# Attention: order of the row-reciprocal transpose and the value matmuls on the tensor engine

A Trainium2 kernel in raw Bass, reviewed for correctness before it was run.

## The reference

~~~python
import jax, jax.numpy as jnp
from jax import lax
import numpy as np
D_MODEL = 1024
BATCH = 1
SEQ = 2048
DEPTH = 1
DEC_BATCH = 1
DEC_SEQ = 32
PAST_LEN = 128
CHUNK = 64
QBLK = 128
MIX_WIDTH = D_MODEL
MLA_HEADS = 8
MLA_NOPE = 64
MLA_ROPE = 32
MLA_V = 64
Q_LORA = 384
KV_LORA = 256
ROPE_BASE = 10000.0
MLA_OUT = MLA_HEADS * MLA_V
MLA_IN = Q_LORA + KV_LORA + MLA_ROPE
MLA_SCALE = (MLA_NOPE + MLA_ROPE) ** -0.5
RWKV_HEADS = 8
RWKV_N = 64
RWKV_DIM = RWKV_HEADS * RWKV_N
DECAY_LORA = 64
AAA_LORA = 64
GATE_LORA = 128
RWKV_IN = 3 * RWKV_DIM + DECAY_LORA + AAA_LORA + GATE_LORA
IN_WIDTH = MLA_IN + RWKV_IN
N_GROUPS = 4
EXPERTS_PER_GROUP = 8
N_EXPERTS = N_GROUPS * EXPERTS_PER_GROUP
TOP_K = 2
D_EXPERT = 256
MOE_BLK = 256
LN_EPS = 1e-5
RMS_EPS = 1e-6
GN_EPS = 64e-5
NEG_INF = -1e30
DN_ALPHA = (2 * DEPTH) ** 0.25
DN_BETA = (8 * DEPTH) ** -0.25
kernel_name = "hybrid_mla_rwkv7_hmoe_stream_step"
F32 = jnp.float32
def rms_norm(x, g):
    xf = x.astype(F32)
    y = xf * lax.rsqrt(jnp.mean(xf * xf, -1, keepdims=True) + RMS_EPS)
    return (y * g.astype(F32)).astype(x.dtype)
def layer_norm(x, g, b):
    xf = x.astype(F32)
    xc = xf - jnp.mean(xf, -1, keepdims=True)
    var = jnp.mean(xc * xc, -1, keepdims=True)
    return (xc * lax.rsqrt(var + LN_EPS) * g.astype(F32) + b.astype(F32)).astype(x.dtype)
def rope_tables(pos):
    inv = ROPE_BASE ** (-jnp.arange(0, MLA_ROPE, 2, dtype=F32) / MLA_ROPE)
    ang = pos.astype(F32)[:, None] * inv[None, :]
    return jnp.cos(ang), jnp.sin(ang)
def apply_rope(x, cos, sin):
    half = MLA_ROPE // 2
    xf = x.astype(F32)
    x1, x2 = xf[..., :half], xf[..., half:]
    return jnp.concatenate([x1 * cos - x2 * sin, x1 * sin + x2 * cos], -1).astype(x.dtype)
def chunk_mask(qpos, kpos):
    return (kpos // CHUNK)[None, :] <= (qpos // CHUNK)[:, None]
def mla_block_attend(qn, qp, kn, kp, v, qpos, kpos):
    s = jnp.einsum('bqhd,bkhd->bhqk', qn, kn) + jnp.einsum('bqhr,bkr->bhqk', qp, kp)
    s = jnp.where(chunk_mask(qpos, kpos), s.astype(F32) * MLA_SCALE, NEG_INF)
    p = jax.nn.softmax(s, axis=-1).astype(v.dtype)
    return jnp.einsum('bhqk,bkhd->bqhd', p, v)
def mla_prompt(q_nope, q_pe, ckv, kpe, w_ukv, pos):
    kv = jnp.einsum('bsl,lhe->bshe', ckv, w_ukv)
    k_nope, v = kv[..., :MLA_NOPE], kv[..., MLA_NOPE:]
    outs = []
    for i in range(q_nope.shape[1] // QBLK):
        lo, hi = i * QBLK, (i + 1) * QBLK
        outs.append(mla_block_attend(q_nope[:, lo:hi], q_pe[:, lo:hi], k_nope[:, :hi], kpe[:, :hi],
                                     v[:, :hi], pos[lo:hi], pos[:hi]))
    return jnp.concatenate(outs, axis=1)
def mla_sample(q_nope, q_pe, ckv, kpe, past_ckv, past_kpe, w_ukv, pos):
    ckv_all = jnp.concatenate([past_ckv.astype(ckv.dtype), ckv], axis=1)
    kpe_all = jnp.concatenate([past_kpe.astype(kpe.dtype), kpe], axis=1)
    kpos = jnp.arange(ckv_all.shape[1], dtype=jnp.int32)
    w_uk, w_uv = w_ukv[..., :MLA_NOPE], w_ukv[..., MLA_NOPE:]
    q_lat = jnp.einsum('bqhd,lhd->bqhl', q_nope, w_uk)
    s = jnp.einsum('bqhl,bkl->bhqk', q_lat, ckv_all) + jnp.einsum('bqhr,bkr->bhqk', q_pe, kpe_all)
    s = jnp.where(chunk_mask(pos, kpos), s.astype(F32) * MLA_SCALE, NEG_INF)
    p = jax.nn.softmax(s, axis=-1).astype(ckv_all.dtype)
    o_lat = jnp.einsum('bhqk,bkl->bqhl', p, ckv_all)
    return jnp.einsum('bqhl,lhd->bqhd', o_lat, w_uv)
def wkv_scan(r, w, k, v, a, b, s0):
    def step(s, inp):
        rt, wt, kt, vt, at, bt = inp
        sa = jnp.einsum('bhij,bhj->bhi', s, at)
        s = s * wt[:, :, None, :] + sa[..., None] * bt[:, :, None, :] + vt[..., None] * kt[:, :, None, :]
        return s, jnp.einsum('bhij,bhj->bhi', s, rt)
    xs = tuple(jnp.moveaxis(t.astype(F32), 1, 0) for t in (r, w, k, v, a, b))
    s_fin, y = lax.scan(step, s0.astype(F32), xs, unroll=8)
    return s_fin, jnp.moveaxis(y, 0, 1)
def rwkv7_mixer(pr, wkv0, shift0, mu_shift, w0, w2, a0, a2, g2, k_k, k_a, r_k, lnx_g, lnx_b):
    B, S, _ = pr.shape
    prev = jnp.concatenate([shift0[:, None, :].astype(pr.dtype), pr[:, :-1]], axis=1)
    u = pr + mu_shift * (prev - pr)
    o1, o2, o3 = RWKV_DIM, 2 * RWKV_DIM, 3 * RWKV_DIM
    o4, o5 = o3 + DECAY_LORA, o3 + DECAY_LORA + AAA_LORA
    r, k, v = u[..., :o1], u[..., o1:o2], u[..., o2:o3]
    w_lo, a_lo, g_lo = u[..., o3:o4], u[..., o4:o5], u[..., o5:]
    wl = (w0 + jnp.tanh(w_lo) @ w2).astype(F32)
    decay = jnp.exp(-jnp.exp(-jax.nn.softplus(-wl) - 0.5))
    a = jax.nn.sigmoid((a0 + a_lo @ a2).astype(F32))
    g = jax.nn.sigmoid(g_lo) @ g2
    hs = (B, S, RWKV_HEADS, RWKV_N)
    kf = k.astype(F32)
    kk = (kf * k_k).reshape(hs)
    kk = kk / jnp.maximum(jnp.sqrt(jnp.sum(kk * kk, -1, keepdims=True)), 1e-12)
    kh = (kf * (1.0 + (a - 1.0) * k_a)).reshape(hs)
    rf = r.astype(F32).reshape(hs)
    vh = v.astype(F32).reshape(hs)
    s_fin, y = wkv_scan(rf, decay.reshape(hs), kh, vh, -kk, kk * a.reshape(hs), wkv0)
    yc = y - jnp.mean(y, -1, keepdims=True)
    y = yc * lax.rsqrt(jnp.mean(yc * yc, -1, keepdims=True) + GN_EPS)
    y = y.reshape(B, S, RWKV_DIM) * lnx_g + lnx_b
    bonus = jnp.sum(rf * kh * r_k, -1, keepdims=True) * vh
    y = y + bonus.reshape(B, S, RWKV_DIM)
    return (y * g.astype(F32)).astype(pr.dtype), s_fin
def token_mixers(x, pos0, past_ckv, past_kpe, wkv0, shift0, mix_w):
    (w_in, q_norm_g, kv_norm_g, w_uq, w_ukv, mu_shift, w0, w2, a0, a2, g2,
     k_k, k_a, r_k, lnx_g, lnx_b, w_o) = mix_w
    B, S, _ = x.shape
    proj = jnp.einsum('bsd,de->bse', x, w_in)
    c_q = proj[..., :Q_LORA]
    c_kv = proj[..., Q_LORA:Q_LORA + KV_LORA]
    k_pe = proj[..., Q_LORA + KV_LORA:MLA_IN]
    pr = proj[..., MLA_IN:]
    q = jnp.einsum('bsl,lhe->bshe', rms_norm(c_q, q_norm_g), w_uq)
    ckv = rms_norm(c_kv, kv_norm_g)
    pos = pos0 + jnp.arange(S, dtype=jnp.int32)
    cos, sin = rope_tables(pos)
    q_nope = q[..., :MLA_NOPE]
    q_pe = apply_rope(q[..., MLA_NOPE:], cos[:, None, :], sin[:, None, :])
    kpe = apply_rope(k_pe, cos, sin)
    if past_ckv is None:
        attn = mla_prompt(q_nope, q_pe, ckv, kpe, w_ukv, pos)
    else:
        attn = mla_sample(q_nope, q_pe, ckv, kpe, past_ckv, past_kpe, w_ukv, pos)
    rw, wkv_fin = rwkv7_mixer(pr, wkv0, shift0, mu_shift, w0, w2, a0, a2, g2,
                              k_k, k_a, r_k, lnx_g, lnx_b)
    mixed = jnp.concatenate([attn.reshape(B, S, MLA_OUT).astype(x.dtype), rw], axis=-1)
    out = jnp.einsum('bsm,md->bsd', mixed, w_o)
    return out, ckv, kpe, wkv_fin, pr[:, -1]
def hier_moe(h, moe_w):
    w_gr, b_gr, w_er, b_er, w_eg, w_eu, w_ed = moe_w
    T, D = h.shape
    g_logits = (h @ w_gr + b_gr).astype(F32)
    g_prob = jax.nn.softmax(g_logits, -1)
    grp = jnp.argmax(g_logits, -1).astype(jnp.int32)
    p_grp = jnp.take_along_axis(g_prob, grp[:, None], axis=-1)
    e_logits = (h @ w_er + b_er).astype(F32).reshape(T, N_GROUPS, EXPERTS_PER_GROUP)
    e_in = jnp.take_along_axis(e_logits, grp[:, None, None], axis=1)[:, 0]
    top_p, top_i = lax.top_k(jax.nn.softmax(e_in, -1), TOP_K)
    gate = top_p / jnp.sum(top_p, -1, keepdims=True) * p_grp
    expert = grp[:, None] * EXPERTS_PER_GROUP + top_i.astype(jnp.int32)
    A = T * TOP_K
    flat_e = expert.reshape(A)
    order = jnp.argsort(flat_e)
    e_sorted = flat_e[order]
    tok = order // TOP_K
    counts = jnp.zeros((N_EXPERTS,), jnp.int32).at[flat_e].add(1)
    blocks_per_e = (counts + MOE_BLK - 1) // MOE_BLK
    blk_end = jnp.cumsum(blocks_per_e)
    blk_start = blk_end - blocks_per_e
    row_start = jnp.cumsum(counts) - counts
    dest = blk_start[e_sorted] * MOE_BLK + (jnp.arange(A, dtype=jnp.int32) - row_start[e_sorted])
    n_blk = -(-A // MOE_BLK) + N_EXPERTS
    block_e = jnp.minimum(jnp.searchsorted(blk_end, jnp.arange(n_blk, dtype=jnp.int32), side='right'),
                          N_EXPERTS - 1)
    xs = jnp.zeros((n_blk * MOE_BLK, D), h.dtype).at[dest].set(h[tok])
    def run_block(args):
        xb, e = args
        return (jax.nn.silu(xb @ w_eg[e]) * (xb @ w_eu[e])) @ w_ed[e]
    ys = lax.map(run_block, (xs.reshape(n_blk, MOE_BLK, D), block_e)).reshape(n_blk * MOE_BLK, D)
    y_a = ys[dest] * gate.reshape(A)[order][:, None].astype(h.dtype)
    return jnp.zeros((T, D), h.dtype).at[tok].add(y_a)
def trunk_layer(x, pos0, past_ckv, past_kpe, wkv0, shift0, mix_w, moe_w, ln1_g, ln1_b, ln2_g, ln2_b):
    m, ckv, kpe, wkv, sh = token_mixers(x, pos0, past_ckv, past_kpe, wkv0, shift0, mix_w)
    h = layer_norm(DN_ALPHA * x + m, ln1_g, ln1_b)
    B, S, D = h.shape
    f = hier_moe(h.reshape(B * S, D), moe_w).reshape(B, S, D)
    y = layer_norm(DN_ALPHA * h + f, ln2_g, ln2_b)
    return y, ckv, kpe, wkv, sh
def setup_inputs(seed: int = 0) -> dict:
    key = jax.random.key(seed)
    ks = iter(jax.random.split(key, 48))
    def nrm(shape, scale):
        return jax.random.normal(next(ks), shape, F32) * scale
    def unif(shape, lo, hi):
        return jax.random.uniform(next(ks), shape, F32, lo, hi)
    L = DEPTH
    return {
        "x_prompt": nrm((BATCH, SEQ, D_MODEL), 1.0),
        "x_sample": nrm((DEC_BATCH, DEC_SEQ, D_MODEL), 1.0),
        "cache_ckv": nrm((L, DEC_BATCH, PAST_LEN, KV_LORA), 1.0),
        "cache_kpe": nrm((L, DEC_BATCH, PAST_LEN, MLA_ROPE), 1.0),
        "state_wkv": nrm((L, DEC_BATCH, RWKV_HEADS, RWKV_N, RWKV_N), 0.3),
        "state_shift": nrm((L, DEC_BATCH, RWKV_IN), 1.0),
        "w_in": nrm((L, D_MODEL, IN_WIDTH), D_MODEL ** -0.5),
        "q_norm_g": 1.0 + nrm((L, Q_LORA), 0.05),
        "kv_norm_g": 1.0 + nrm((L, KV_LORA), 0.05),
        "w_uq": nrm((L, Q_LORA, MLA_HEADS, MLA_NOPE + MLA_ROPE), Q_LORA ** -0.5),
        "w_ukv": nrm((L, KV_LORA, MLA_HEADS, MLA_NOPE + MLA_V), KV_LORA ** -0.5),
        "mu_shift": unif((L, RWKV_IN), 0.0, 1.0),
        "w0": unif((L, RWKV_DIM), -6.0, -1.5),
        "w2": nrm((L, DECAY_LORA, RWKV_DIM), 0.5 * DECAY_LORA ** -0.5),
        "a0": nrm((L, RWKV_DIM), 0.5),
        "a2": nrm((L, AAA_LORA, RWKV_DIM), AAA_LORA ** -0.5),
        "g2": nrm((L, GATE_LORA, RWKV_DIM), GATE_LORA ** -0.5),
        "k_k": 0.85 + nrm((L, RWKV_DIM), 0.05),
        "k_a": 1.0 + nrm((L, RWKV_DIM), 0.05),
        "r_k": nrm((L, RWKV_HEADS, RWKV_N), 0.1),
        "lnx_g": 1.0 + nrm((L, RWKV_DIM), 0.05),
        "lnx_b": nrm((L, RWKV_DIM), 0.01),
        "w_o": nrm((L, MIX_WIDTH, D_MODEL), MIX_WIDTH ** -0.5 * DN_BETA),
        "ln1_g": 1.0 + nrm((L, D_MODEL), 0.05),
        "ln1_b": nrm((L, D_MODEL), 0.01),
        "w_gr": nrm((L, D_MODEL, N_GROUPS), D_MODEL ** -0.5),
        "b_gr": nrm((L, N_GROUPS), 0.01),
        "w_er": nrm((L, D_MODEL, N_EXPERTS), D_MODEL ** -0.5),
        "b_er": nrm((L, N_EXPERTS), 0.01),
        "w_eg": nrm((L, N_EXPERTS, D_MODEL, D_EXPERT), D_MODEL ** -0.5),
        "w_eu": nrm((L, N_EXPERTS, D_MODEL, D_EXPERT), D_MODEL ** -0.5),
        "w_ed": nrm((L, N_EXPERTS, D_EXPERT, D_MODEL), D_EXPERT ** -0.5 * DN_BETA),
        "ln2_g": 1.0 + nrm((L, D_MODEL), 0.05),
        "ln2_b": nrm((L, D_MODEL), 0.01),
    }
def reference(x_prompt, x_sample, cache_ckv, cache_kpe, state_wkv, state_shift,
              w_in, q_norm_g, kv_norm_g, w_uq, w_ukv, mu_shift, w0, w2, a0, a2, g2,
              k_k, k_a, r_k, lnx_g, lnx_b, w_o, ln1_g, ln1_b,
              w_gr, b_gr, w_er, b_er, w_eg, w_eu, w_ed, ln2_g, ln2_b):
    B = x_prompt.shape[0]
    past = cache_ckv.shape[2]
    hp, hs = x_prompt, x_sample
    p_ckv, p_kpe, p_wkv, p_sh = [], [], [], []
    s_ckv, s_kpe, s_wkv, s_sh = [], [], [], []
    for l in range(DEPTH):
        mix_w = (w_in[l], q_norm_g[l], kv_norm_g[l], w_uq[l], w_ukv[l], mu_shift[l], w0[l], w2[l],
                 a0[l], a2[l], g2[l], k_k[l], k_a[l], r_k[l], lnx_g[l], lnx_b[l], w_o[l])
        moe_w = (w_gr[l], b_gr[l], w_er[l], b_er[l], w_eg[l], w_eu[l], w_ed[l])
        wkv_zero = jnp.zeros((B, RWKV_HEADS, RWKV_N, RWKV_N), F32)
        sh_zero = jnp.zeros((B, RWKV_IN), hp.dtype)
        hp, c1, k1, w1_, s1 = trunk_layer(hp, 0, None, None, wkv_zero, sh_zero, mix_w, moe_w,
                                          ln1_g[l], ln1_b[l], ln2_g[l], ln2_b[l])
        hs, c2, k2, w2_, s2 = trunk_layer(hs, past, cache_ckv[l], cache_kpe[l], state_wkv[l],
                                          state_shift[l], mix_w, moe_w,
                                          ln1_g[l], ln1_b[l], ln2_g[l], ln2_b[l])
        p_ckv.append(c1); p_kpe.append(k1); p_wkv.append(w1_); p_sh.append(s1)
        s_ckv.append(c2); s_kpe.append(k2); s_wkv.append(w2_); s_sh.append(s2)
    return (hp, hs,
            jnp.stack(p_ckv), jnp.stack(p_kpe), jnp.stack(p_wkv), jnp.stack(p_sh),
            jnp.stack(s_ckv), jnp.stack(s_kpe), jnp.stack(s_wkv), jnp.stack(s_sh))
_drawn_inputs = setup_inputs
def setup_inputs(seed=0):
    import zlib
    import numpy as np
    out = dict(_drawn_inputs(seed))
    spreads = {}
    factors = {'q_norm_g': 4.84,
     'lnx_g': 3.332,
     'lnx_b': 21.748,
     'ln1_b': 3.813,
     'b_gr': 8.0,
     'b_er': 15.241,
     'ln2_b': 5.682}
    for name, (base, spread) in spreads.items():
        noise = np.random.default_rng([zlib.crc32(name.encode()), seed]).standard_normal(out[name].shape)
        drawn = base * np.exp(spread * noise) if base else spread * noise
        out[name] = __import__('jax').numpy.asarray(drawn.astype(out[name].dtype))
    for name, factor in factors.items():
        out[name] = (out[name] * factor).astype(out[name].dtype)
    return out
~~~

## The kernel before

This version passed the check below.

Parts that the change does not touch are left out, as marked.

~~~python
from contextlib import ExitStack
import numpy as np
import concourse.bass as bass
from concourse import mybir
F32 = mybir.dt.float32
I32 = mybir.dt.int32
ALU = mybir.AluOpType
ACT = mybir.ActivationFunctionType
AX = mybir.AxisListType
P = 128
D = 1024
SEQ, DEC, PAST = 2048, 32, 128
NT = SEQ // P + 1
TOK = NT * P
H = 8
NOPE, ROPE, VD = 64, 32, 64
QK = NOPE + ROPE
QL, KVL = 384, 256
CQ, CKV = QL // P, KVL // P
NPR = 14
WCOL = QL + KVL + NPR * P + 2 * ROPE
PE_COL = QL + KVL + NPR * P
KC = D // P
NG, EPG, FE = 4, 8, 256
NE = NG * EPG
NR = NG + NE
ASSIGN = 2 * (SEQ + DEC)
NBLK = (ASSIGN + NE * (P - 1)) // P
SLOTS = 4
ROUTE_GAP = 22
ALPHA = 2.0 ** 0.25
SCALE = float(QK) ** -0.5
LN_EPS, RMS_EPS, GN_EPS = 1e-5, 1e-6, 64e-5
LOGW = float(np.exp(-0.5))
LEVELS = 6
PE_ORDER = ("acaaabacaaabaaabaaaaaaaaaaaaaaaabbbbaabaabaaababbbababababab"
            "aaabaabaababbbbbbb")
ACT_ORDER = "bbbcbbbcbabbabbababcaaaabbabbbb"
VEC_ORDER = "cbbbbbbbbcabbbbcbbabbbbcbbbbbbbbbababababbabbbbbbaab"
SP_ORDER = "bcbbaabaabaacaab"
SP_ORDER = "bbcaabbbacaaaaab"
LAST_PE_ORDER = "cbc" + "b" * 8 + "ddd" + "bdbdb" + "bd" * 7 + "bddbdbdbdbddbdbb"
LAST_ACT_ORDER = "bbbcbbbcbbbbbbbcdbddddbbbbb"
LAST_VEC_ORDER = "cbbbbbbbbcbbbbcbbbbbbcbbbbbbbbbbbbbbbbbbbddbdddb"
STEPS = {
# ... lines 46 to 123 left out
class Steps:
    def __init__(self, nc, ctx, name, names=None):
        self.sem = ctx.enter_context(nc.semaphore(name))
        self.name, self.names, self.seen = name, STEPS.get(name, ()) if names is None else names, 0
        self.per = len(self.names)
    def mark(self, ins, name):
        assert self.names[self.seen] == name, (self.name, self.seen, name)
# ... lines 131 to 137 left out
class Dmas:
    def __init__(self, nc, ctx, name, n, start=0):
        self.sem = nc.alloc_semaphore(name) if ctx is None else ctx.enter_context(nc.semaphore(name))
# ... lines 141 to 145 left out
class Turn:
# ... lines 147 to 149 left out
    def ahead(self, *values):
        for counts, name, turn in values if not isinstance(self.i, int) else ():
            v = counts.done(self.i + turn, name) if name else counts.done(self.i + turn)
            reg = self.eng.alloc_register(f"v{len(self.known)}_{counts.sem.name}")
            self.eng.reg_mov(reg, v)
            self.known[counts.sem.name, name, turn] = reg
# ... lines 156 to 245 left out
def first_of_attention(nc):
    KT = SEQ // P + 2
# ... lines 248 to 290 left out
def mixer(nc, io, scr):
    KT = SEQ // P + 2
    ahead = scr["first_of_attention"] = first_of_attention(nc)
    with ExitStack() as ctx:
        def sb(name, shape, dt=F32):
            return ctx.enter_context(nc.sbuf_tensor("mx_" + name, shape, dt))
        bank = [ctx.enter_context(nc.psum_tensor(f"mx_bank{b}", [P, 512], F32)) for b in range(8)]
# ... lines 298 to 349 left out
        AR = sb("AR", [P, 4, 2, 2, 64])
        vt = sb("vt", [P, 8, VD])
        BB = sb("BB", [P, 8, 2, 64])
        U, RB = BB[:, :, 0, :], BB[:, :, 1, :]
        MK = sb("MK", [P, 8, 2, 64])
        L, T = (sb(name, [P, 8, 64]) for name in "LT")
        Z = sb("Z", [P, 8, 32])
        Gs, SA = sb("Gs", [P, 8, VD]), sb("SA", [P, 8, VD])
        bt, kt = sb("bt", [P, 8, 64]), sb("kt", [P, 8, 64])
        S = sb("S", [P, 4, VD])
# ... lines 360 to 369 left out
        A = {n: Steps(nc, ctx, "project_" + n) for n in ("tensor", "vector", "scalar")}
        B = {n: Steps(nc, ctx, "rwkv_" + n) for n in ("tensor", "vector", "scalar", "gpsimd")}
# ... lines 372 to 375 left out
        w_queries, ident_in = (ctx.enter_context(nc.semaphore("mx_" + n)) for n in ("w_queries", "ident_in"))
        w_part = [ctx.enter_context(nc.semaphore(f"mx_w_part{k}")) for k in range(4)]
        w_latent = [ctx.enter_context(nc.semaphore(f"mx_w_latent{k}")) for k in range(CQ + CKV)]
        w_rope = ctx.enter_context(nc.semaphore("mx_w_rope"))
        setup = ctx.enter_context(nc.semaphore("mx_setup"))
        passed = ctx.enter_context(nc.semaphore("mx_passed"))
        kv_made, k_kept, v_kept = (ctx.enter_context(nc.semaphore("mx_" + n)) for n in ("kv_made", "k_kept", "v_kept"))
        first_x, first_xT = (ctx.enter_context(nc.semaphore("mx_first_" + n)) for n in ("x", "xT"))
        biases = ctx.enter_context(nc.semaphore("mx_biases"))
        selected = ctx.enter_context(nc.semaphore("mx_selected"))
# ... lines 386 to 396 left out
        GROUPS = ((3, 0, 12, 14), (1, 1, 4, 8), (0, 0, 0, 4), (2, 1, 8, 12))
# ... lines 398 to 1092 left out
                    mask = mask.unsqueeze(1).to_broadcast([P, 8, mask.shape[1], mask.shape[2]])
                    t.w(ten, f"Z{lev}")
                    t.mark(v.tensor_tensor(Z[:].rearrange("p h (k b) -> p h k b", b=2 ** lev), view(bank[5]), mask, ALU.mult), f"Z{lev}")
                    yield
                    t.w(ten, f"U{lev}")
                    o = odd(U, lev)
                    do(v.tensor_tensor(o, view(bank[6]), o, ALU.add), f"U{lev}")
                    if lev < LEVELS - 1:
                        t.mark(v.transpose(T[:], U), f"T{lev}")
                    yield
                def added(c):
                    return b8[6][:, 4 * c:4 * c + 4, :]
                t.w(ten, "state_add0")
                do(v.tensor_tensor(S[:], added(0), Sp[:, 0:4, :], ALU.add), "half_sum")
                t.mark(v.tensor_tensor(Sp[:, 4:8, :], S[:], bc(over[:], VD), ALU.mult), "state_mid1")
                yield
                t.w(ten, "state_add1")
                do(v.tensor_tensor(S[:], added(1), Sp[:, 4:8, :], ALU.add), "state_sum")
                do(v.tensor_tensor(S[:], S[:], ep[:, :, 1, 64:65].to_broadcast([P, 4, VD]), ALU.mult), "state")
            def heads_out(t):
                do = t.do
                t.w(oten, "y_mean")
                do(v.tensor_tensor(ys[:], ys[:], b4[4], ALU.subtract), "y_centred")
                yield
                t.w(oact, "y_root")
                do(v.reciprocal(yq[:], yq[:]), "y_rs")
                yield
                do(v.tensor_tensor(ys[:], ys[:], yq[:], ALU.mult), "y_normed")
                yield
                t.w(oact, "y_gain")
                do(v.tensor_tensor(ys[:], ys[:], bon[:], ALU.add), "y_bonus")
                t.w(act, "g_kept")
                do(v.tensor_tensor(ys[:], ys[:], gk[:], ALU.mult), "gated")
            def first_pair(t):
                if t.i < NT - 1:
                    return
                for n in range(5):
                    v.wait_ge(kv_made, n + 6)
                    k = min(4, KT - 4 * n)
                    v.tensor_copy(ahead.tiles["vals"][:, 4 * n:4 * n + k, :],
                                  bank[(n + 1) % 4][:, 0:k * P].rearrange("p (a n) -> p a n", a=k)).then_inc(v_kept, 1)
                    yield
            layered(v, NT, (("a", 0, avec, project), ("b", 1, vec, rwkv), ("c", 2, ovec, heads_out), ("d", 1, None, first_pair)),
                    VEC_ORDER, LAST_VEC_ORDER)
def transposed_out(scr):
    return scr["attn"].rearrange("t n -> (t n)").rearrange("(n t) -> n t", t=TOK)
def attention(nc, io, scr):
    KT = SEQ // P + 2
    attnT = transposed_out(scr)
    AHEAD, SB, TB = 4, 5, 2
    LAG = 3
    NP, NPT = 4, 14
    BURST = 3
    def groups(j):
        if j == NT - 1:
            return [(KT - 2, 2, DEC)]
        return [(k, min(4, j + 1 - k), P) for k in range(0, j + 1, 4)]
    chunks = [(j, h, g) for j in range(NT) for h in range(2) for g in range(len(groups(j)))]
    count = len(chunks)
    place = {c: n for n, c in enumerate(chunks)}
    def width(n):
        j, h, g = chunks[n]
        k0, k, last = groups(j)[g]
        return (k - 1) * P + last, g == len(groups(j)) - 1 and j < NT - 1
    def ends(n):
        return n == count - 1 or chunks[n + 1][:2] != chunks[n][:2]
    pairs = [(j, g, s) for j in range(NT) for g in range(len(groups(j))) for s in range(groups(j)[g][1])]
    share, row_end = {}, {}
    step, free = 0, 0
    for i, (j, g, s) in enumerate(pairs):
        step = max(step, place[j, 1, g] + LAG, free)
        while share.get(step, 0) == BURST:
            step += 1
        share[step] = share.get(step, 0) + 1
        if i + 1 == len(pairs) or pairs[i + 1][0] != j:
            row_end[step] = j
            free = step + 2
    steps = max(max(share) + 1, count)
    last_use = {n: max(m for m in range(count) if m % NP == n % NP) for n in range(NP)}
    def in_order(ahead, before, at, after):
        names = [x for n in range(min(AHEAD, count)) for x in ahead(n)]
        for n in range(steps):
            names += ahead(n + AHEAD) if n + AHEAD < count else []
            names += before(n) + (at(n) if n < count else []) + after(n)
        return names
    def none(n):
        return []
    def pv_names(n):
        first = sum(share.get(m, 0) for m in range(n))
        out = []
        for j, g, s in pairs[first:first + share.get(n, 0)]:
            if s == groups(j)[g][1] - 1:
                out.append(f"PV{j}_{g}")
        return out + ([f"recT{row_end[n]}"] if n in row_end else [])
    def max_names(n):
        j, h, g = chunks[n]
        return [f"max{n}"] + ([f"rowmax{j}_{h}", f"negmax{j}_{h}"] if ends(n) else [])
    def sum_names(n):
        if n < LAG - 1 or n - LAG + 1 >= count or not ends(n - LAG + 1):
            return []
        j, h, g = chunks[n - LAG + 1]
        return [f"sum{j}_{h}", f"sum_rec{j}_{h}", f"rec_wide{j}_{h}"]
    def out_names(n):
        return [f"out_{row_end[n - 1]}"] if n - 1 in row_end else []
    KV = [f"K{n}" for n in range(5)]
    VV = [f"V{n}" for n in range(5)]
    ten_names = KV + VV + in_order(lambda n: [f"S{n}"], pv_names, lambda n: [f"PT{n}"], none)
    vec_names = VV + in_order(max_names, lambda n: sum_names(n) + out_names(n), lambda n: [f"PT{n}"], none)
    vec_names += out_names(steps)
    act_names = KV + [x for n in range(steps + 1) for x in
                      ([f"exp{n}"] if n < count else []) + ([f"rec{row_end[n - 1]}"] if n - 1 in row_end else [])]
    pol_names = [f"corner{n}" for n in range(count) if width(n)[1]]
    with ExitStack() as ctx:
        def sb(name, shape, dt=F32):
            return ctx.enter_context(nc.sbuf_tensor("at_" + name, shape, dt))
        bank = [ctx.enter_context(nc.psum_tensor(f"at_bank{b}", [P, 512], F32)) for b in range(8)]
        given = scr["first_of_attention"]
        fence = ctx.enter_context(nc.sbuf_tensor("at_fence", [P, given.bytes // 4], F32))
        lat, w, ident = (given.tiles[n] for n in ("lat", "w", "at_ident"))
        kT, qT = ([given.tiles[f"{n}{h}"] for h in range(2)] for n in ("kT", "qT"))
        latents, w_in, q_in = given.latents, given.w_in, given.q_in
        ahead = scr["first_of_router"] = first_of_router(nc)
        vals = given.tiles["vals"]
        mx = sb("mx", [P, 5])
        nm = sb("nm", [P, NT, 2])
        nms = sb("nms", [P, NT, 2])
        sums = sb("sums", [P, NT, 2, 5])
        total = sb("total", [P, 1])
        rec = sb("rec", [P, 1])
        ones = sb("ones", [P, 64])
        wide = sb("wide", [P, 2, 64])
        recb = sb("recb", [P, P])
        zero = sb("zero", [P, 64])
        PQ = sb("PQ", [P, NP, 4 * P])
        PT = sb("PT", [P, NPT, 4, P])
        o_sb = sb("o_sb", [P, NT, P])
        ten, vec, act, pol = (Steps(nc, ctx, "attention_" + n, names) for n, names in (
            ("tensor", ten_names), ("vector", vec_names), ("scalar", act_names), ("gpsimd", pol_names)))
        setup = ctx.enter_context(nc.semaphore("at_setup"))
        o_out = Dmas(nc, ctx, "at_o_out", 1, 1)
        block = ctx.enter_context(nc.Block())
        turns = H // 2
        last_out = f"out_{NT - 1}"
        def given_ahead(eng, own, names):
            assert own.seen == 0 and list(own.names[:len(names)]) == list(names)
            eng.sem_inc(own.sem, len(names))
            own.seen = len(names)
        def keys(h):
            return slice(0, QK) if h == 0 else slice(0, P)
        @block.sync
        def _(sp):
            sp.sem_inc(o_out.sem, 16)
            put, go = ahead.tiles, ahead.consts.go
            for name in ("w_o", "w_r"):
                go(sp.dma_start(put[name][:], io[name].rearrange("p (a n) -> p a n", a=KC)))
            go(sp.dma_start(put["rows"][:], io["ln1"].rearrange("(o a) n -> o a n", o=1).to_broadcast([P, 2, D])))
            go(sp.dma_start(put["small"][:], io["small"].to_broadcast([P, NR + NG + EPG])))
            go(sp.dma_start(put["ro_ident"][:], io["ident"]))
            go(sp.dma_start(put["eps"][:, 0:1], io["eps"]))
            go(sp.dma_start(put["vcol"][:, 0:NT], io["vcol"]))
            ahead.mix_in.go(sp.dma_start(put["mix_r"][:], scr["rwT"].rearrange("(c p) n -> p c n", p=P)[:, :, 0:P]))
            ahead.x_in.go(sp.dma_start(put["ro_x"][:], io["x"][0]))
            last_scores = f"S{count - 1}"
            def loads(t, woven_in):
                t.ahead((ten, "V4", -1), (ten, last_scores, -1))
                i = t.i if isinstance(t.i, int) else sp.snap(t.i)
                heads = [bass.ds(2 * t.i + h if isinstance(t.i, int) else sp.snap(t.i * 2 + h), 1) for h in range(2)]
                yield
                if isinstance(t.i, int) and t.i == 0:
                    return
                t.w0(ten, "V4")
                load_pair_weights(sp, io, given, heads)
                t.w0(ten, last_scores)
                load_pair_queries(sp, scr, given, heads)
            def stores(t, woven_in):
                t.ahead((vec, last_out, 0))
                rows = bass.ds(t.i * P if isinstance(t.i, int) else sp.snap(t.i * P), P)
                yield
                t.w(vec, last_out)
                o_out.go(sp.dma_start(attnT[rows, :], o_sb[:].rearrange("p a n -> p (a n)")))
            woven(sp, turns, None, None, loads, stores, "abab")
            sp.wait_ge(o_out.sem, o_out.done(turns - 1))
        @block.gpsimd
        def _(g):
            g.memset(sums[:], 0.0).then_inc(setup, 1)
            g.memset(mx[:], -3e38).then_inc(setup, 1)
            g.memset(zero[:], 0.0).then_inc(setup, 1)
# ... lines 1280 to 1292 left out
        def _(a):
            a.wait_ge(setup, 4)
            def turn(t):
# ... lines 1296 to 1302 left out
                for n in range(steps + 1):
                    if n < count:
# ... lines 1305 to 1311 left out
                        b = bank[n % SB]
                        full = wd - 64 if corner else wd
                        ins = a.activation(PQ[:, n % NP, 0:full], b[:, 0:full], ACT.Exp, bias=bias, scale=SCALE,
                                           accum_out=sums[:, j, h, 1 + gi:2 + gi])
                        if corner:
                            ins = a.activation(PQ[64:P, n % NP, full:wd], b[64:P, full:wd], ACT.Exp, bias=bias[64:P],
                                               scale=SCALE, accum_out=sums[64:P, j, h, 0:1])
                        t.mark(ins, f"exp{n}")
                    if n - 1 in row_end:
                        j = row_end[n - 1]
                        t.w(ten, f"recT{j}")
                        if j > 0:
                            t.w(vec, f"out_{j - 1}")
                        else:
                            t.w0(vec, last_out)
                        t.mark(a.activation(recb[:], bank[7][:, P:2 * P], ACT.Copy), f"rec{j}")
            engine_loop(a, act, turns, turn)
        @block.tensor
        def _(pe):
            pe.wait_ge(latents.sem, latents.done(0))
            pe.wait_ge(setup, 4)
            def scores(t, n):
                j, h, gi = chunks[n]
                k0 = groups(j)[gi][0]
                wd, _ = width(n)
                if n >= SB:
                    t.w(act, f"exp{n - SB}")
                t.mark(pe.matmul(bank[n % SB][:, 0:wd], qT[h][keys(h), j * P:(j + 1) * P],
                                 kT[h][keys(h), k0 * P:k0 * P + wd], start=True, stop=True), f"S{n}")
            def transposes(t, n):
                wd, corner = width(n)
                t.w(act, f"exp{n}")
                if n >= TB:
                    t.w(vec, f"PT{n - TB}")
                if corner:
                    t.w(pol, f"corner{n}")
                for c in range(0, wd, P):
                    rows = min(P, wd - c)
                    ins = pe.transpose(bank[SB + n % TB][0:rows, c:c + P], PQ[:, n % NP, c:c + rows], ident[:, :])
                t.mark(ins, f"PT{n}")
            def values(t):
                for j in range(NT):
                    gs = groups(j)
                    for gi, (k0, k, last) in enumerate(gs):
                        m0, m1 = place[j, 0, gi], place[j, 1, gi]
                        t.w(vec, f"PT{m1}")
                        if gi == 0:
                            if j > 0:
                                t.w(vec, f"out_{j - 1}")
                            else:
                                t.w0(vec, last_out)
                        for s in range(k):
                            rows = last if s == k - 1 else P
                            end = gi == len(gs) - 1 and s == k - 1
                            for h, m in ((0, m0), (1, m1)):
                                ins = pe.matmul(bank[7][64 * h:64 * h + 64, 0:P], vals[0:rows, k0 + s, 64 * h:64 * h + 64],
                                                PT[0:rows, m % NPT, s, :], start=(gi == 0 and s == 0), stop=end)
                            if s == k - 1:
                                t.mark(ins, f"PV{j}_{gi}")
                            yield
            def row_rec(t, j):
                t.w(vec, f"rec_wide{j}_1")
                t.mark(pe.transpose(bank[7][:, P:2 * P], wide[:].rearrange("p a n -> p (a n)"), ident[:, :]), f"recT{j}")
            def turn(t):
                t.arrived(w_in)
                t.w0(vec, last_out)
                t.w0(act, f"exp{count - 1}")
                if t.i == 0:
                    given_ahead(pe, ten, KV + VV)
                for n in range(5) if t.i > 0 else ():
                    wd = min(512, KT * P - 512 * n)
                    for c in range(CKV):
                        ins = pe.matmul(bank[n][:, 0:wd], w[:, c, 0:P], lat[:, c, 512 * n:512 * n + wd],
                                        start=(c == 0), stop=(c == CKV - 1))
                    t.mark(ins, f"K{n}")
                for n in range(5) if t.i > 0 else ():
                    b = bank[5 + n % 3]
                    if n >= 3:
                        t.w(vec, f"V{n - 3}")
                    for k in range(4 * n, min(4 * n + 4, KT)):
                        for c in range(CKV):
                            ins = pe.matmul(b[:, (k % 4) * P:(k % 4 + 1) * P], lat[:, c, k * P:(k + 1) * P],
                                            w[:, c, P:2 * P], start=(c == 0), stop=(c == CKV - 1))
                    t.mark(ins, f"V{n}")
                t.w(act, "K4")
                t.w(vec, "V4")
                t.arrived(q_in)
                for n in range(AHEAD):
                    scores(t, n)
                v = values(t)
                for n in range(steps):
                    if n + AHEAD < count:
                        scores(t, n + AHEAD)
                    for _ in range(share.get(n, 0)):
                        next(v)
                    if n in row_end:
                        row_rec(t, row_end[n])
                    if n < count:
                        transposes(t, n)
                for _ in v:
                    pass
            engine_loop(pe, ten, turns, turn)
        @block.vector
        def _(v):
            v.wait_ge(setup, 4)
            def maxima(t, n):
                j, h, gi = chunks[n]
                wd, corner = width(n)
                t.w(ten, f"S{n}")
                b = bank[n % SB]
                if corner:
                    v.tensor_reduce(mx[64:P, 0:1], b[64:P, wd - 64:wd], AX.X, ALU.max)
                    wd -= 64
                elif j == NT - 1:
                    v.tensor_reduce(mx[64:P, 0:1], b[64:P, 0:64], AX.X, ALU.max)
                t.do(v.tensor_reduce(mx[:, 1 + gi:2 + gi], b[:, 0:wd], AX.X, ALU.max), f"max{n}")
                if ends(n):
                    one = nm[:, j, h:h + 1]
                    t.do(v.tensor_reduce(one, mx[:, 0:2 + gi], AX.X, ALU.max, negate=True), f"rowmax{j}_{h}")
                    t.mark(v.tensor_scalar(nms[:, j, h:h + 1], one, SCALE, None, ALU.mult), f"negmax{j}_{h}")
            def row_sum(t, n):
                j, h, gi = chunks[n]
                t.w(act, f"exp{n}")
                t.do(v.tensor_reduce(total[:], sums[:, j, h, 0:2 + gi], AX.X, ALU.add), f"sum{j}_{h}")
                t.do(v.reciprocal(rec[:], total[:]), f"sum_rec{j}_{h}")
                if h == 0:
                    if j > 0:
                        t.w(ten, f"recT{j - 1}")
                    else:
                        t.w0(ten, f"recT{NT - 1}")
                t.mark(v.tensor_scalar(wide[:, h, :], ones[:], rec[:, 0:1], None, ALU.mult), f"rec_wide{j}_{h}")
            def output(t, j):
                t.w(act, f"rec{j}")
                if j == 0:
                    t.left(o_out)
                t.mark(v.tensor_tensor(o_sb[:, j, :], bank[7][:, 0:P], recb[:], ALU.mult), f"out_{j}")
            def turn(t):
                if t.i == 0:
                    given_ahead(v, vec, VV)
                for n in range(5) if t.i > 0 else ():
                    t.w(ten, f"V{n}")
                    k = min(4, KT - 4 * n)
                    t.mark(v.tensor_copy(vals[:, 4 * n:4 * n + k, :],
                                         bank[5 + n % 3][:, 0:k * P].rearrange("p (a n) -> p a n", a=k)), f"V{n}")
                for n in range(AHEAD):
                    maxima(t, n)
                for n in range(steps + 1):
                    if n + AHEAD < count:
                        maxima(t, n + AHEAD)
                    if sum_names(n):
                        row_sum(t, n - LAG + 1)
                    if n - 1 in row_end:
                        output(t, row_end[n - 1])
                    if n < count:
                        t.w(ten, f"PT{n}")
                        if n >= NPT:
                            j, _, g = chunks[n - NPT]
                            t.w(ten, f"PV{j}_{g}")
                        wd, _ = width(n)
                        full, rest = wd // P, wd % P
                        b = bank[SB + n % TB]
                        ins = v.tensor_copy(PT[:, n % NPT, 0:full, :], b[:, 0:full * P].rearrange("p (a n) -> p a n", a=full))
                        if rest:
                            ins = v.tensor_copy(PT[0:rest, n % NPT, full, :], b[0:rest, full * P:(full + 1) * P])
                        t.mark(ins, f"PT{n}")
            engine_loop(v, vec, turns, turn)
def router(nc, io, scr, keep):
    for name, shape in (("acc", (TOK + P, D)), ("hx", (TOK + P, D))):
        scr[name] = nc.dram_tensor("scr_" + name, shape, F32, kind=_SCRATCH_KIND).ap()
    attnT = transposed_out(scr)
    oh, gate, lgs = keep["onehot"], keep["gate"], keep["logits"]
    with ExitStack() as ctx:
        def sb(name, shape, dt=F32):
            return ctx.enter_context(nc.sbuf_tensor("ro_" + name, shape, dt))
        bank = [ctx.enter_context(nc.psum_tensor(f"ro_bank{b}", [P, 512], F32)) for b in range(8)]
        b4 = [b[:, :].rearrange("p (a n) -> p a n", a=4) for b in bank]
        given = scr["first_of_router"]
        w_o, w_r, rows, small, ident, eps, mix_r, x = (given.tiles[n] for n in ("w_o", "w_r", "rows", "small", "ro_ident",
                                                                                 "eps", "mix_r", "ro_x"))
        vcol = given.tiles["vcol"][:, 0:NT]
        bias, prio4, prio8 = small[:, 0:NR], small[:, NR:NR + NG], small[:, NR + NG:]
        consts, mix_in, x_in = given.consts, given.mix_in, given.x_in
        mix_a = sb("mix_a", [P, 4, P])
        ahead = scr["first_of_dispatch"] = Placed(nc, top_of_weights(nc) - 4 * (3 * P + 96 + 56), cst=[3, P], nums=[96], cols=[56])
        ahead.consts = Dmas(nc, None, "di_consts", 3)
        r = sb("r", [P, D])
        n = sb("n", [P, D])
        h = sb("h", [P, D])
        ha = sb("ha", [P, D])
        blank = sb("blank", [P, D])
        hT = sb("hT", [P, KC, P])
        st = sb("st", [P, 2, 6])
        mv = sb("mv", [P, 2])
        rstd, nmr = sb("rstd", [P, 1]), sb("nmr", [P, 1])
        one = sb("one", [P, 8, NT])
        ohg = sb("ohg", [P, NT, NG])
        eg = sb("eg", [P, NT, NG])
        ing = sb("ing", [P, NT, NE])
        ein, e2, pr8, o1, o2 = (sb(name, [P, NT, EPG]) for name in ("ein", "e2", "pr8", "o1", "o2"))
        A = {e: Steps(nc, ctx, "proj_" + e) for e in ("tensor", "vector", "scalar", "gpsimd")}
        B = {e: Steps(nc, ctx, "route_" + e) for e in ("tensor", "vector", "scalar")}
        aten, avec, aact, apol = A["tensor"], A["vector"], A["scalar"], A["gpsimd"]
        bten, bvec, bact = B["tensor"], B["vector"], B["scalar"]
        chosen = ctx.enter_context(nc.semaphore("ro_chosen"))
        exps = ctx.enter_context(nc.semaphore("ro_exps"))
        at_in = Dmas(nc, ctx, "ro_at_in", 1)
        h_out = Dmas(nc, ctx, "ro_h_out", 1, 1)
        acc_out = Dmas(nc, ctx, "ro_acc_out", 1, 1)
        blank_out = Dmas(nc, ctx, "ro_blank_out", 2)
        blanked = ctx.enter_context(nc.semaphore("ro_blanked"))
        block = ctx.enter_context(nc.Block())
        @block.sync
        def _(sp):
            put, go = ahead.tiles, ahead.consts.go
            count = io["nums"].shape[1]
            go(sp.dma_start(put["cst"][:], io["cst3"].rearrange("p (a n) -> p a n", a=3)))
            go(sp.dma_start(put["nums"][:, 0:count], io["nums"].to_broadcast([P, count])))
            go(sp.dma_start(put["cols"][:, 0:3 * NT], io["cols"]))
            sp.sem_inc(h_out.sem, 16)
            sp.sem_inc(acc_out.sem, 16)
            sp.wait_ge(blanked, 1)
            for name in ("hx", "acc"):
                blank_out.go(sp.dma_start(scr[name][TOK:TOK + P, :], blank[:]))
            def tile(t):
                static = isinstance(t.i, int)
                return (bass.ds(t.i * P if static else sp.snap(t.i * P), P), bass.ds(t.i if static else sp.snap(t.i), 1))
            def proj(t, woven_in):
# ... lines 1539 to 1629 left out
        def _(v):
# ... lines 1631 to 1665 left out
            lg = lgs[:].rearrange("p (t n) -> p t n", n=NR)
            groups, experts_ = lg[:, :, 0:NG], lg[:, :, NG:NR]
            top, first, prob, gap, egap, share = (one[:, k, :] for k in range(6))
            do(v.tensor_reduce(top, groups, AX.X, ALU.max))
            tt(eg[:], groups, bc(top, NG), ALU.subtract)
            tt(ohg[:], groups, bc(top, NG), ALU.is_equal)
            tt(ohg[:], ohg[:], bm(prio4, NT), ALU.mult)
            do(v.tensor_reduce(first, ohg[:], AX.X, ALU.max))
# ... lines 1674 to 1703 left out
def dispatch(nc, io, scr, keep):
    oh = keep["onehot"]
    row_gate = oh[:, 0:NBLK]
    with ExitStack() as ctx:
        def sb(name, shape, dt=F32):
            return ctx.enter_context(nc.sbuf_tensor("di_" + name, shape, dt))
        KB = SEQ // P + 1
        NA = 2 * NT
        SPLIT = (NT - 1) * NE
        PARTS = ((0, 9), (9, 18), (18, 26), (26, NA))
        pb = [ctx.enter_context(nc.psum_tensor(f"di_pb{b}", [P, 512], F32)) for b in range(4)]
        rows = ctx.enter_context(nc.psum_tensor("di_rows", [P, 512], F32))
        turned = ctx.enter_context(nc.psum_tensor("di_turned", [P, 512], F32))
        spread = ctx.enter_context(nc.psum_tensor("di_spread", [P, 512], F32))
# ... lines 1718 to 1743 left out
        vec = ctx.enter_context(nc.semaphore("di_vec"))
        consts = given.consts.sem
        summed = ctx.enter_context(nc.semaphore("di_summed"))
        counted = ctx.enter_context(nc.semaphore("di_counted"))
        marked = ctx.enter_context(nc.semaphore("di_marked"))
        placed = ctx.enter_context(nc.semaphore("di_placed"))
        columns = ctx.enter_context(nc.semaphore("di_columns"))
        turns = ctx.enter_context(nc.semaphore("di_turns"))
        quartered = ctx.enter_context(nc.semaphore("di_quartered"))
        listed = ctx.enter_context(nc.semaphore("di_listed"))
        spreads = ctx.enter_context(nc.semaphore("di_spreads"))
# ... lines 1755 to 1853 left out
def experts(nc, io, scr, keep):
    with ExitStack() as ctx:
        def sb(name, shape, dt=F32):
            return ctx.enter_context(nc.sbuf_tensor("ex_" + name, shape, dt))
        FC = FE // P
        gate_b, up_b, turn_b, down_b = ([ctx.enter_context(nc.psum_tensor(f"ex_{n}{b}", [P, 512], F32)) for b in range(2)]
# ... lines 1860 to 1863 left out
        listed = ctx.enter_context(nc.semaphore("ex_listed"))
# ... lines 1865 to 1874 left out
        ready = ctx.enter_context(nc.semaphore("ex_weights_ready"))
# ... lines 1876 to 2064 left out
def combine(nc, io, scr, keep):
    NB = 5
    with ExitStack() as ctx:
        def sb(name, shape, dt=F32):
            return ctx.enter_context(nc.sbuf_tensor("co_" + name, shape, dt))
# ... lines 2070 to 2075 left out
        rows_in = ctx.enter_context(nc.semaphore("co_rows_in"))
        eps_in = ctx.enter_context(nc.semaphore("co_eps_in"))
        r_in = [ctx.enter_context(nc.semaphore(f"co_r_in{k}")) for k in range(NB)]
        o_out = [ctx.enter_context(nc.semaphore(f"co_o_out{k}")) for k in range(NB)]
        summed, centred, squared, rooted, gained, inverted, done = (
            ctx.enter_context(nc.semaphore("co_" + name)) for name in
# ... lines 2082 to 2084 left out
        def _(sp):
# ... lines 2086 to 2103 left out
            for k in range(NB):
                sp.wait_ge(o_out[k], 16 * len(range(k, NT, NB)))
        @block.vector
        def _(v):
# ... lines 2108 to 2160 left out
def _shape_constants():
# ... lines 2162 to 2178 left out
    rope = np.tile(both.transpose(0, 3, 2, 1), (1, 4, 1, 1)).astype(f).reshape(NT, P, 2 * P)
# ... lines 2180 to 2185 left out
def _layout(a):
# ... lines 2187 to 2220 left out
    c["masks"] = np.stack([np.tile((-LOGW / 2) * valid[:, None, :], (1, P, 1)),
                           np.tile(valid[:, None, :], (1, P, 1))], 2).astype(f).reshape(NT, P, 2 * P)
# ... lines 2223 to 2242 left out
    again = np.tile((1 - valid[NT - 1])[:, None] * P, (1, NT))
# ... lines 2244 to 2247 left out
def program(nc, io, scr):
    mixer(nc, io, scr)
    attention(nc, io, scr)
    with ExitStack() as ctx:
        def kept(name, cols, dt=F32):
            return ctx.enter_context(nc.sbuf_tensor("kept_" + name, [P, cols], dt))
# ... lines 2254 to 2261 left out
_SCRATCH = dict(kpeT=(ROPE, TOK), ckvT=(KVL, TOK), qT=(H, QK, TOK), rwT=(512, TOK), attn=(TOK, 512), h=(TOK, D),
                table=((NBLK + 2) * P, 1), ys=(NBLK * P, D))
_OUTS = dict(y_out=(TOK, D), ckv_out=(NT, P, KVL), kpe_out=(NT, P, ROPE), edge_out=(NT, P, 2 * NPR),
             state_out=(NT, P, 256))
_SCRATCH_KIND = "Internal"
# ... lines 2267 to 2274 left out
def kernel(**inputs):
# ... lines 2276 to 2279 left out
    for name, a in _layout(inputs).items():
        arrays["in_" + name] = np.ascontiguousarray(a)
        io[name] = nc.dram_tensor("in_" + name, a.shape, mybir.dt.from_np(a.dtype), kind="ExternalInput").ap()
    for name, shape in _OUTS.items():
        io[name] = nc.dram_tensor("out_" + name, shape, F32, kind="ExternalOutput").ap()
    scr = {name: nc.dram_tensor("scr_" + name, shape, F32, kind=_SCRATCH_KIND).ap() for name, shape in _SCRATCH.items()}
# ... lines 2286 to 2288 left out
~~~

## The change

At the step where a row of queries finishes, the tensor engine now transposes the softmax reciprocals (`recT`) before it issues that step's probability-times-value matmuls. The scalar engine can then copy the reciprocals out of PSUM while the last matmuls still run, which shortens the path to the scaled output. The list of tensor steps is reordered to match. The vector engine's `output` gains a wait on the row's last `PV` step, which `recT` no longer implies.

~~~diff
--- before.py
+++ after.py
@@ -1182,9 +1182,9 @@
         out = []
         for j, g, s in pairs[first:first + share.get(n, 0)]:
             if s == groups(j)[g][1] - 1:
                 out.append(f"PV{j}_{g}")
-        return out + ([f"recT{row_end[n]}"] if n in row_end else [])
+        return ([f"recT{row_end[n]}"] if n in row_end else []) + out
     def max_names(n):
         j, h, g = chunks[n]
         return [f"max{n}"] + ([f"rowmax{j}_{h}", f"negmax{j}_{h}"] if ends(n) else [])
     def sum_names(n):
@@ -1401,12 +1401,12 @@
                 v = values(t)
                 for n in range(steps):
                     if n + AHEAD < count:
                         scores(t, n + AHEAD)
+                    if n in row_end:
+                        row_rec(t, row_end[n])
                     for _ in range(share.get(n, 0)):
                         next(v)
-                    if n in row_end:
-                        row_rec(t, row_end[n])
                     if n < count:
                         transposes(t, n)
                 for _ in v:
                     pass
@@ -1441,8 +1441,9 @@
                         t.w0(ten, f"recT{NT - 1}")
                 t.mark(v.tensor_scalar(wide[:, h, :], ones[:], rec[:, 0:1], None, ALU.mult), f"rec_wide{j}_{h}")
             def output(t, j):
                 t.w(act, f"rec{j}")
+                t.w(ten, f"PV{j}_{len(groups(j)) - 1}")
                 if j == 0:
                     t.left(o_out)
                 t.mark(v.tensor_tensor(o_sb[:, j, :], bank[7][:, 0:P], recb[:], ALU.mult), f"out_{j}")
             def turn(t):
~~~

## The check

The check is the build for the chip, then a run in the instruction-level simulator with its race detector on. The run must end, and the outputs must be finite and agree with the reference within bounds. The ways it can end:

A. it passes
B. a data race: two accesses to the same memory (SBUF, PSUM or DRAM) that nothing orders, a PSUM bank conflict among them
C. a semaphore race: a wait that different increments can meet, or an increment or clear that is not ordered with a wait and can change what the wait sees
D. deadlock or hang: instructions wait on each other for ever, whether the build finds the cycle, the simulator stops, or the run times out
E. NaN or inf turns up in an output or on the way
F. wrong values: finite, but they differ from the reference by more than the check allows
G. a read of memory that was never written or still holds another tile's data, or an access out of bounds
H. the build refuses the kernel: no space, an operand or instruction that the hardware rules do not allow, or a check of the builder such as low-precision accumulation
I. the chip stops the program with an error

## The review, before the run

**Step counts: safe.** `pv_names` now puts `recT` before the `PV` names, and the tensor `turn` calls `row_rec` before `next(v)`, so the order that `mark` asserts still agrees. `free = step + 2` keeps two rows out of one step.

**Deadlock: none found.** `recT{j}` waits for `rec_wide{j}_1`, produced in vector trip m+2, where m is the row's last chunk. That trip needs scores, exps and transposes issued by tensor step m+2, and the `recT` of earlier rows, which the tensor engine issues before `recT{j}`. `recT` comes at step m+3 or later. The new vector wait on `PV` depends on earlier `PT` copies and earlier outputs.

**SBUF: safe.** `wide` is rewritten only after `recT{j-1}`. `PT` and `PQ` reuse is unchanged. The sums of `PV` in `bank[7][:, 0:P]` are read by `output` only after the new `PV` wait.

**Bank 7 deserves the least trust.** It holds both the accumulators (columns 0:128) and the transposed reciprocals (columns 128:256). Previously its three users took strict turns: PV, `recT`, ACT `rec`, DVE `out`, then the next row's PV after `t.w(vec, f"out_{j - 1}")`. The schedule gives:
- row 0: step 4, one piece
- row 1: step 6, two pieces
- row 2: step 8, three pieces
- row 3: step 10 with three pieces and step 11 with one

1. **ACT against PE in row 0.** ACT does `t.w(ten, "recT0")` and reads `bank[7][:, P:2 * P]`. PE issues the PV matmuls into `bank[7][:, 0:P]` directly after `recT0`, with no wait on `rec0`. The added wait protects only the vector engine. The columns are disjoint, but the bank and quadrants are the same. The Trainium skill's PSUM page says two engines there at once collide even on disjoint columns. This recurs in every row.

2. **Same bytes, rows 0 and 1.** `recT1` writes columns 128:256, which `rec0` reads.
   - The old order reached `recT1` only after row 1's first PV had waited for `out_0`, and hence for `rec0`.
   - Row 1 lies wholly in step 6, so `row_rec` now runs before that wait.
   - Its own wait, `rec_wide1_1`, is marked in vector trip 5 by `row_sum`, before `output(t, 0)` in the same trip.
   - `scores(10)` waits for `exp5`, but ACT issues `rec0` after `exp5`. `transposes(5)` also waits only for `exp5`, `PT3` and its corner.
   - Nothing visible orders `rec0`'s read before `recT1`'s write. `out_0`'s read of the bank is unordered with `recT1` too. Row 2 at step 8 repeats the pattern.

   Timing may happen to favour the read, but a race detector looks for an ordering edge.

3. **Accumulation, rows 3 to 15.** At step 11 three pieces of row 3 are already summed and the group is open.
   - If `pe.transpose` carries the first-matmul flag, as a standalone transpose normally would, it clears the written-bits of bank 7 over all four quadrants. The PSUM page gives the whole 2 KiB bank as the zero region.
   - The last piece (`start=False`) then overwrites the sum, leaving only key tile 3.
   - Rows with at most three pieces (0, 1, 2, 16) escape.
   - On a chip the output would be finite and wrong.

**Turn boundary: safe.** `t.w0(vec, last_out)` at the head of the tensor turn covers row 0 against the previous turn's row 16. Shapes, dtypes and allocations are unchanged.

The unordered accesses begin with row 0, before any accumulator is damaged, and the detector acts during the run. The remaining doubt is whether the lost partial sums are reported instead.

A 2%, B 82%, C 1%, D 2%, E 1%, F 10%, G 1%, H 1%, I 0%

Forecast: B

## The result

The version failed with a data race.

~~~text
PsumBankConflict: PSUM bank conflict (core 0): Activation READ(at_bank7) and the earlier PE WRITE(at_bank7) both use PSUM bank 7, partitions 0-31, and nothing orders them: the earlier instruction is PE instruction #9302 and engine Activation is only synchronized with PE instructions through #9301. Two engines may not access one 2048-byte PSUM bank within the same 32-partition quadrant at the same time, reads included and whether or not their bytes overlap (here partitions 0-63 on PE and 0-127 on Activation): the bank is one single-ported RAM per partition and the hardware does not arbitrate. On trn2 the NEFF runs to completion and NRT reports TRAINIUM_NC_ERROR_TYPE_PSUM_COLLISION (NRT_EXEC_COMPLETED_WITH_ERR, code 1004), a colliding read can return corrupted data and a colliding Activation or DVE write is mostly dropped; measured for every pairing of a PE write, an Activation read or write and a DVE read or write in one block, clean across quadrants and across banks. Order the two with a semaphore wait, or put them on different banks. (neuron-cc's scheduler fences such pairs, in a pass concourse does not run; Tile serializes the accesses to each PSUM bank.)
Prior Instruction I-17977 :  PE Matmult wait:S[attention_vector]>=356 out=[dt.float32@at_bank7_set:[[512, 64], [1, 128]]] in=[dt.float32@at_PT_set:[[7168, 128], [1, 128]], dt.float32@pl_vals_56_set:[[2304, 128], [1, 64]]] start_tensor_calc=True stop_tensor_calc=True tile_size=(128, 64) tile_position=(0, 0) 
Current Instruction I-16801 : ACT Activation wait:S[attention_vector]>=356 out=[dt.float32@at_recb_set:[[128, 128], [1, 128]]] in=[dt.float32@at_bank7_set+128:[[512, 128], [1, 128]], 0, 1, 0] func=ActivationFunctionType.Copy  update:S[attention_scalar]++1
~~~

## The repair

A later version passed the same check. Against the failing version:

~~~diff
--- before.py
+++ after.py
@@ -1194,19 +1194,19 @@
         return [f"sum{j}_{h}", f"sum_rec{j}_{h}", f"rec_wide{j}_{h}"]
     def out_names(n):
         return [f"out_{row_end[n - 1]}"] if n - 1 in row_end else []
     KV = [f"K{n}" for n in range(5)]
     VV = [f"V{n}" for n in range(5)]
     ten_names = KV + VV + in_order(lambda n: [f"S{n}"], pv_names, lambda n: [f"PT{n}"], none)
     vec_names = VV + in_order(max_names, lambda n: sum_names(n) + out_names(n), lambda n: [f"PT{n}"], none)
     vec_names += out_names(steps)
     act_names = KV + [x for n in range(steps + 1) for x in
-                      ([f"exp{n}"] if n < count else []) + ([f"rec{row_end[n - 1]}"] if n - 1 in row_end else [])]
+                      ([f"exp{n}"] if n < count else []) + ([f"rec{row_end[n]}"] if n in row_end else [])]
     pol_names = [f"corner{n}" for n in range(count) if width(n)[1]]
     with ExitStack() as ctx:
         def sb(name, shape, dt=F32):
             return ctx.enter_context(nc.sbuf_tensor("at_" + name, shape, dt))
         bank = [ctx.enter_context(nc.psum_tensor(f"at_bank{b}", [P, 512], F32)) for b in range(8)]
         given = scr["first_of_attention"]
         fence = ctx.enter_context(nc.sbuf_tensor("at_fence", [P, given.bytes // 4], F32))
         lat, w, ident = (given.tiles[n] for n in ("lat", "w", "at_ident"))
         kT, qT = ([given.tiles[f"{n}{h}"] for h in range(2)] for n in ("kT", "qT"))
@@ -1311,26 +1311,26 @@
                         bias = nms[:, j, h:h + 1]
                         b = bank[n % SB]
                         full = wd - 64 if corner else wd
                         ins = a.activation(PQ[:, n % NP, 0:full], b[:, 0:full], ACT.Exp, bias=bias, scale=SCALE,
                                            accum_out=sums[:, j, h, 1 + gi:2 + gi])
                         if corner:
                             ins = a.activation(PQ[64:P, n % NP, full:wd], b[64:P, full:wd], ACT.Exp, bias=bias[64:P],
                                                scale=SCALE, accum_out=sums[64:P, j, h, 0:1])
                         t.mark(ins, f"exp{n}")
-                    if n - 1 in row_end:
-                        j = row_end[n - 1]
+                    if n in row_end:
+                        j = row_end[n]
                         t.w(ten, f"recT{j}")
                         if j > 0:
                             t.w(vec, f"out_{j - 1}")
                         else:
                             t.w0(vec, last_out)
-                        t.mark(a.activation(recb[:], bank[7][:, P:2 * P], ACT.Copy), f"rec{j}")
+                        t.mark(a.activation(recb[:], bank[SB + n % TB][:, 0:P], ACT.Copy), f"rec{j}")
             engine_loop(a, act, turns, turn)
         @block.tensor
         def _(pe):
             pe.wait_ge(latents.sem, latents.done(0))
             pe.wait_ge(setup, 4)
             def scores(t, n):
                 j, h, gi = chunks[n]
                 k0 = groups(j)[gi][0]
                 wd, _ = width(n)
@@ -1363,21 +1363,28 @@
                         for s in range(k):
                             rows = last if s == k - 1 else P
                             end = gi == len(gs) - 1 and s == k - 1
                             for h, m in ((0, m0), (1, m1)):
                                 ins = pe.matmul(bank[7][64 * h:64 * h + 64, 0:P], vals[0:rows, k0 + s, 64 * h:64 * h + 64],
                                                 PT[0:rows, m % NPT, s, :], start=(gi == 0 and s == 0), stop=end)
                             if s == k - 1:
                                 t.mark(ins, f"PV{j}_{gi}")
                             yield
-            def row_rec(t, j):
+            def row_rec(t, n):
+                j = row_end[n]
                 t.w(vec, f"rec_wide{j}_1")
-                t.mark(pe.transpose(bank[7][:, P:2 * P], wide[:].rearrange("p a n -> p (a n)"), ident[:, :]), f"recT{j}")
+                if n >= TB:
+                    t.w(vec, f"PT{min(n - TB, count - 1)}")
+                if j > 0:
+                    t.w(act, f"rec{j - 1}")
+                else:
+                    t.w0(act, f"rec{NT - 1}")
+                t.mark(pe.transpose(bank[SB + n % TB][:, 0:P], wide[:].rearrange("p a n -> p (a n)"), ident[:, :]), f"recT{j}")
             def turn(t):
                 t.arrived(w_in)
                 t.w0(vec, last_out)
                 t.w0(act, f"exp{count - 1}")
                 if t.i == 0:
                     given_ahead(pe, ten, KV + VV)
                 for n in range(5) if t.i > 0 else ():
                     wd = min(512, KT * P - 512 * n)
                     for c in range(CKV):
@@ -1397,21 +1404,23 @@
                 t.w(vec, "V4")
                 t.arrived(q_in)
                 for n in range(AHEAD):
                     scores(t, n)
                 v = values(t)
                 for n in range(steps):
                     if n + AHEAD < count:
                         scores(t, n + AHEAD)
                     if n in row_end:
-                        row_rec(t, row_end[n])
+                        row_rec(t, n)
                     for _ in range(share.get(n, 0)):
                         next(v)
+                    if n in row_end and n < count:
+                        t.w(act, f"rec{row_end[n]}")
                     if n < count:
                         transposes(t, n)
                 for _ in v:
                     pass
             engine_loop(pe, ten, turns, turn)
         @block.vector
         def _(v):
             v.wait_ge(setup, 4)
             def maxima(t, n):
~~~

## Which parts matter

Each of these was run through the same check:

- only the part of the repair at lines 1203 to 1203 (from `([f"exp{n}"] if n < count else []) + ([f"rec{row_end[n - 1]}"] if n - `) of the failing version: was refused by the build ("AssertionError: ('attention_scalar', 10, 'exp5') /   line 180, in engine_loop: body(Turn(eng, own, i)) /   line 1319, in turn: t.mark(ins, f"exp{n}")")
- only the part of the repair at lines 1320 to 1321 (from `if n - 1 in row_end:`) of the failing version: was refused by the build ("AssertionError: ('attention_scalar', 10, 'rec0') /   line 180, in engine_loop: body(Turn(eng, own, i)) /   line 1327, in turn: t.mark(a.activation(recb[:], bank[7][:, P:2 * P], ACT.Copy), f"rec{j}")")
- only the part of the repair at lines 1406 to 1409 (from `row_rec(t, row_end[n])`) of the failing version: was refused by the build ("AssertionError: ('attention_tensor', 23, 'recT4') /   line 1406, in turn: row_rec(t, n) /   line 1374, in row_rec: t.mark(pe.transpose(bank[7][:, P:2 * P], wide[:].rearrange("p a n -> p (a n)"), ident[:, :]), f"recT{j}")")
- the repair without its part at lines 1203 to 1203 (from `([f"exp{n}"] if n < count else []) + ([f"rec{row_end[n - 1]}"] if n - `) of the failing version: was refused by the build ("AssertionError: ('attention_scalar', 10, 'rec0') /   line 180, in engine_loop: body(Turn(eng, own, i)) /   line 1327, in turn: t.mark(a.activation(recb[:], bank[SB + n % TB][:, 0:P], ACT.Copy), f"rec{j}")")
- the repair without its part at lines 1320 to 1321 (from `if n - 1 in row_end:`) of the failing version: was refused by the build ("AssertionError: ('attention_scalar', 10, 'exp5') /   line 180, in engine_loop: body(Turn(eng, own, i)) /   line 1319, in turn: t.mark(ins, f"exp{n}")")
- the repair without its part at lines 1372 to 1374 (from `def row_rec(t, j):`) of the failing version: was refused by the build ("AssertionError: ('attention_tensor', 23, 'recT4') /   line 1406, in turn: row_rec(t, n) /   line 1374, in row_rec: t.mark(pe.transpose(bank[7][:, P:2 * P], wide[:].rearrange("p a n -> p (a n)"), ident[:, :]), f"recT{j}")")

## Why

The conflict is in row 0, between `rec0` on the scalar engine and the first `PV` matmul on the tensor engine.

The tensor instruction in the message can be identified. It writes 64 partitions by 128 columns of bank 7 at offset 0, with both start and stop set. In `values`, start is `(gi == 0 and s == 0)` and stop is `end`, so both hold only for a row with one key piece. Row 0 is the only such row, because the last row has two. Tile position (0, 0) makes it head h=0. The scalar instruction is the copy `a.activation(recb[:], bank[7][:, P:2 * P], ACT.Copy)`, reading at offset 128.

Row 0 ends at step 4, since `place[0, 1, 0]` is 1 and `LAG` is 3. The failing version calls `row_rec` first in that step and then `next(v)`:

1. The tensor engine issues `recT0` into bank 7, columns 128 to 255.
2. It then issues the two `PV` matmuls into columns 0 to 127 of the same bank.
3. The scalar engine waits for `recT0` and reads columns 128 to 255.

The scalar engine waits for no later tensor instruction, and the matmuls do not wait for `rec0`. This agrees with "only synchronized with PE instructions through #9301": #9301 is evidently `recT0`, and #9302 the matmul after it.

Both instructions show a wait for 356. One turn has 5 + 82 + 68 + 102 + 17 + 82 = 356 vector steps (V, max, row maxima, sums, outputs, PT). That fits `t.w0(vec, last_out)`, which orders both against the previous turn but not against each other.

Before the change `recT` was issued after the row's last `PV`. The wait for `recT` therefore covered the matmuls, and the next row's first `PV` waited for `out_{j-1}`, which follows `rec`. The change's new `PV` wait in `output` orders only the vector engine.

The repair is a cure. `recT` and `rec` move to `bank[SB + n % TB]`, bank 5 or 6, so the scalar engine leaves bank 7 to the `PV` writes and the `output` reads, which already wait for each other. The borrowed bank needs its own ordering:

- `t.w(vec, f"PT{min(n - TB, count - 1)}")` makes `recT` wait for the vector copy that last read the bank.
- `t.w(act, f"rec{row_end[n]}")` holds `transposes(t, n)` until the reciprocals are read.
- The `rec{j - 1}` wait, or `t.w0` at the turn's start, protects the previous reciprocals. Where the other wait applies it repeats that order; it matters for `recT16`, because row 15 ends at step 84, beyond `count`, where the other wait is not issued.

Moving `rec` from scalar trip n + 1 to trip n, and the matching change to `act_names`, place the read in the step in which the tensor engine waits for it. `row_rec(t, n)` supplies the step that selects the bank.

All the partial runs stopped at the name assertion in `mark`. They show that the scalar names and the scalar loop must change together, and that the `row_rec` signature must change together with its call. None isolates the bank move or any single wait.

Two further hazards read from the code are not what the run reported. `recT1` at step 6 could overwrite the bytes `rec0` reads. A transpose into bank 7 during an open group, in rows 3 to 15, could clear its written-bits if it carries the first-matmul flag. The bank move removes the second, and the new scalar waits order the first.

Undoing the whole change returns to the version that passed. Keeping bank 7 and making the `PV` matmuls wait for `rec` should also order this pair, but gives up the overlap and leaves the transpose inside the open groups of rows 3 to 15 (not run).

## On a chip

It can fail there too. The tool message and the Trainium skill's PSUM page both say that two engines in one bank and quadrant at once raise a collision (status 1004) even on disjoint columns, and that the colliding read can return wrong data. Here that read could put wrong reciprocals into the attention output; how often the two overlap on a chip is not shown.

## The review in hindsight

The forecast was right, and so was the place. The deciding step is "PE issues the PV matmuls into `bank[7][:, 0:P]` directly after `recT0`, with no wait on `rec0`", joined to the rule that disjoint columns of one bank and quadrant still collide. The tool reports this pair: a row 0 matmul against the scalar copy.

It also saw that "The added wait protects only the vector engine". That is the gap in the change: `recT` used to imply the row's matmuls for the scalar engine too.

The same-bytes race of `recT1` with `rec0` follows from the code as printed, and so do the lost partial sums if the transpose carries the first-matmul flag, but the run reported neither. The choice of B over F rested on the race starting in row 0, ahead of any accumulation damage, and the pair the run reported is in row 0. No real flaw stands out in the reasoning for B.

## What to carry to other kernels

When a step is moved ahead of others on one engine, list every engine that waited on it and ask what else that wait used to cover. Check each consumer that loses cover, not only the one that reads the result: if it shares memory with the steps no longer covered, the two need an order again (a new wait on either engine), or it must leave the shared memory.
Check PSUM by bank and quadrant, not by column: a small side result parked in spare columns of an accumulator's bank ties its reader to every matmul into that bank and quadrant. Moving it to another bank frees the pair, but the borrowed bank's earlier and later users must then be ordered too.
